# A change to a kernel

A Trainium2 kernel in raw Bass. Each change is traced through the code before it is run; then its result is given, and at the end why.

## The inputs

From the reference program:

~~~python
D_MODEL = 2048
BATCH = 1
SEQ = 256
DEPTH = 1
CHUNK = 64
PLE_DIM = 256
ATT_HEAD_DIM = 64
ATT_HEADS = D_MODEL // ATT_HEAD_DIM
ATT_KV_HEADS = ATT_HEADS // 8
WINDOW = 128
WIN_CHUNKS = WINDOW // CHUNK
ROPE_THETA = 10000.0
ATT_WIDTH = ATT_HEADS * ATT_HEAD_DIM
ATT_KV_WIDTH = ATT_KV_HEADS * ATT_HEAD_DIM
DN_KEY_DIM = 128
DN_VAL_DIM = 128
DN_HEADS = D_MODEL // DN_VAL_DIM
DN_QK_WIDTH = DN_HEADS * DN_KEY_DIM
DN_V_WIDTH = DN_HEADS * DN_VAL_DIM
DN_CONV_CH = 2 * DN_QK_WIDTH + DN_V_WIDTH
CONV_WIDTH = 4
D_FF = ((8 * D_MODEL + 3 * 256 - 1) // (3 * 256)) * 256
IN_SPLITS = (ATT_WIDTH, ATT_KV_WIDTH, ATT_KV_WIDTH, DN_QK_WIDTH, DN_QK_WIDTH, DN_V_WIDTH,
             DN_V_WIDTH, DN_HEADS, DN_HEADS, D_MODEL, D_MODEL)
IN_IS_VALUE = (False, False, True, False, False, True, False, False, False, False, False)
IN_WIDTH = sum(IN_SPLITS)
LN_EPS = 1e-5
RMS_EPS = 1e-6
L2_EPS = 1e-6
DEEPNORM_ALPHA = (2.0 * DEPTH) ** 0.25
~~~

The reference program's inputs, by name, type and shape:

~~~text
x: float32 [1, 256, 2048]
p: float32 [1, 1, 256, 256]
w_in: float32 [1, 2048, 14880]
b_in: float32 [1, 14880]
att_sinks: float32 [1, 32]
dn_conv_w: float32 [1, 4, 6144]
dn_a_log: float32 [1, 16]
dn_dt_bias: float32 [1, 16]
dn_norm_g: float32 [1, 128]
w_br_att: float32 [1, 2048, 2048]
w_br_dn: float32 [1, 2048, 2048]
w_out: float32 [1, 2048, 2048]
ln_mix_g: float32 [1, 2048]
ln_mix_b: float32 [1, 2048]
w_ffn_gate: float32 [1, 2048, 5632]
w_ffn_up: float32 [1, 2048, 5632]
w_ffn_down: float32 [1, 5632, 2048]
w_ple_gate: float32 [1, 2048, 2048]
b_ple_gate: float32 [1, 2048]
w_ple_proj: float32 [1, 256, 2048]
ln_ffn_g: float32 [1, 2048]
ln_ffn_b: float32 [1, 2048]
~~~

## The kernel

This version passes the check below. Parts that the changes do not touch are left out, as marked.

~~~python
from contextlib import ExitStack
import numpy as np
import concourse.bass as bass
from concourse import mybir
F32 = mybir.dt.float32
F32R = mybir.dt.float32r
I32 = mybir.dt.int32
ALU = mybir.AluOpType
ACT = mybir.ActivationFunctionType
AX = mybir.AxisListType
ds = bass.ds
P = 128
T = 256
TT = T // P
# ... lines 15 to 18 left out
HEADS = 16
PAIRS = HEADS // 2
# ... lines 21 to 25 left out
LN_EPS, RMS_EPS, L2_EPS = 1e-5, 1e-6, 1e-6
# ... lines 27 to 29 left out
LAST_AT = {1 + c * 54 // 30: c for c in range(31)}
# ... lines 31 to 53 left out
C_IDENT, C_CAUSAL = 0, 128
# ... lines 55 to 62 left out
C_KEEP = C_ONE + 8
C_CUM, C_ONES = C_KEEP, C_KEEP + 128
C_END = C_KEEP + 256
ONCE = {
    "scalar_setup": ("wdb_hi", "ealog", "bcol", "p_hi", "eneg", "yabs", "eabs", "eg", "kdecs"),
    "vector_setup": ("wdb_lo", "k_rot", "dbda_cols", "taps_in", "p_lo", "halves", "sinks_in", "dbda_rows", "dt_sum",
                     "graw", "gcol_in", "gsums_out", "pad_zero", "nbeg"),
    "tensor_setup": ("set_cols", "dbda", "dbda_t", "gsums", "k_cols"),
# ... lines 71 to 82 stand in the diff
def constants():
# ... lines 84 to 87 left out
    c[:, C_CAUSAL:C_CAUSAL + P] = np.where(i <= j, 0.0, -BIG)
# ... lines 89 to 117 left out
def build(nc, A, out):
    ctx = ExitStack()
    with ctx:
        at = [nc.sbuf_base + (-nc.sbuf_base) % 32]
        def place(name, shape, dtype=F32, where=None):
            size = 4
            for n in shape[1:]:
                size *= n
            size += -size % 32
            top = at if where is None else where
            if size >= 1024:
                top[0] += -top[0] % 512
            off = top[0]
            top[0] += size
            assert off + size <= nc.sbuf_usable_end, (name, off, size)
            return nc.alloc_sbuf_tensor_at(name, shape, dtype, offset=off)
# ... lines 134 to 148 left out
        cst = place("cst", [P, C_KEEP])
# ... lines 150 to 152 left out
        beta = place("beta", [P, TT, HEADS])
# ... lines 154 to 159 stand in the diff
        pl = place("pl", [P, 2, T], F32R)
        at[0] += -at[0] % 512
        ws_at = at[0]
        cq = place("cq", [P, 2, T])
        ck = place("ck", [P, 2, T])
# ... lines 165 to 167 left out
        G = place("G", [P, 4, P])
        Em = place("Em", [P, 4, P])
        AT = place("AT", [P, 4, P])
        Tm = place("Tm", [P, 4, P])
        Um = place("Um", [P, 4, P])
        tmp = place("tmp", [P, 4, P])
        QKT = place("QKT", [P, 4, P])
        bv = place("bv", [P, 4, P])
        kd = place("kd", [P, 2, P])
# ... lines 177 to 182 left out
        VU = place("VU", [P, 3, 4, 32])
# ... lines 184 to 190 left out
        pTE = place("pTE", [P, 512], where=o)
        pTO = place("pTO", [P, 512], where=o)
# ... lines 193 to 246 left out
        dense = ctx.enter_context(nc.psum_tensor("dense", [P, 4, 512], F32))
        C = ctx.enter_context(nc.psum_tensor("chain", [P, 4, 512], F32))
        sems = {}
        def sem(name):
            name = ONCE_OF[name][0] if name in ONCE_OF else name
            if name not in sems:
                sems[name] = ctx.enter_context(nc.semaphore(name))
            return sems[name]
        one = cst[:, C_ONE:C_ONE + 1]
        last_mask = cst[:, C_LAST:C_LAST + 64]
        def quadrant(q):
            return slice(32 * q, 32 * q + 32)
# ... lines 259 to 262 left out
        def four(m):
            return m.unsqueeze(1).to_broadcast([P, 4, P])
        def per_pair(m, p):
            return m[:, :, ds(2 * p, 2)].rearrange("p t h -> p h t")
        def by_head(m):
            return m.rearrange("p (h t) -> p h t", h=2)
        def each(m, n):
            return m.unsqueeze(2).to_broadcast([P, n, P])
        def flat(m):
            return m.rearrange("p a b -> p (a b)")
# ... lines 273 to 297 left out
        def _(sp):
# ... lines 299 to 373 left out
                sp.dma_start(out[0][t * P:(t + 1) * P, c], res[:, t, c]).then_inc(sem("stored"), 16)
# ... lines 375 to 380 stand in the diff
            b_in = A["b_in"][0]
# ... lines 382 to 399 left out
            def decay_in(p):
                for h in range(2):
                    pool.dma_start(G[:, 2 * h:2 * h + 2, :].rearrange("p t c -> p (t c)"),
                                   grow[2 * p + h:2 * p + h + 1].rearrange("o t c -> o (t c)").unsqueeze(1).to_broadcast(
                                       [1, P, T])).then_inc(sem("G_in"), 16)
            pool.wait_ge(sem("pad_zero"), due("pad_zero"))
            pool.memset(VU[:, 1], 0.0)
# ... lines 407 to 409 left out
            pool.memset(Um[:], 0.0).then_inc(sem("y_zero"), 1)
            def unit_blocks(p):
# ... lines 412 to 424 stand in the diff
                    pool.wait_ge(sem("qrot"), PAIRS + 1)
                    pool.wait_ge(sem("kvS"), PAIRS + 1)
                else:
                    pool.wait_ge(sem("gate_sum"), n - 1)
                pool.dma_start(gbias2[:, n % 2, :], b_in[GA + 512 * n:GA + 512 * n + 512].partition_broadcast(P)).then_inc(
# ... lines 430 to 435 stand in the diff
                gate_bias(n)
# ... lines 437 to 444 left out
        def _(pe):
# ... lines 446 to 479 left out
            def x_to_cols(b):
# ... lines 481 to 484 left out
                for k in range(2):
                    for t in range(TT):
                        tr = pe.transpose(C[:, b % 4, (2 * k + t) * P:(2 * k + t) * P + P],
                                          xrow[:, t, (2 * b + k) * P:(2 * b + k) * P + P], ident[:])
                tr.then_inc(sem("x_cols"), 1)
            pe.wait_ge(sem("kS_zero"), 1)
# ... lines 491 to 511 left out
            for k in range(2):
                for t in range(TT):
                    tr = pe.transpose(C[:, 3, (2 * k + t) * P:(2 * k + t) * P + P], prow[:, t, k * P:k * P + P], ident[:])
# ... lines 515 to 552 left out
            for g in range(KV):
                for t in range(TT):
# ... lines 555 to 575 stand in the diff
                tr.then_inc(sem("k_rows"), 1)
            def v_to_rows(p):
                pe.wait_ge(sem("silv"), p + 1)
                for h in range(2):
                    for t in range(TT):
                        tr = pe.transpose(C[:, 3, (2 * h + t) * P:(2 * h + t) * P + P], cv[:, h, t * P:t * P + P], ident[:])
                tr.then_inc(sem("v_rows"), 1)
            def q_to_rows(p):
                pe.wait_ge(sem("QKm"), p + 1)
                for x in range(4):
                    tr = pe.transpose(C[:, 1, x * P:x * P + P], cq[:, x // 2, (x % 2) * P:(x % 2) * P + P], ident[:])
                tr.then_inc(sem("q_rows"), 1)
            def inv_level(p, n):
# ... lines 589 to 594 stand in the diff
                for x in range(4):
                    if n < 5:
                        mm = pe.matmul(vu[:, :, x, :], Ym[:, x, :], VU[:, :, x, :], start=True, stop=True)
                    else:
                        mm = pe.matmul(vu[:, 0, x, :], Yz[:, 0, x, :], VU[:, 2, x, :], start=True, stop=True)
                mm.then_inc(sem("x_prod"), 1)
            def inv_last_y(p):
                pe.wait_ge(sem("t_rows"), p + 1)
                for x in range(4):
                    mm = pe.matmul(C[:, 2, x * CH:x * CH + CH], AT[:, x, :], Tm[:, x, 0:CH], start=True, stop=True)
                mm.then_inc(sem("y_prod"), 1)
            def inv_last_x(p):
                pe.wait_ge(sem("y_out"), nth("y_out", 6, p))
                pe.wait_ge(sem("u_other"), p + 1)
                pe.wait_ge(sem("q_eps"), p + 1)
                for x in range(4):
                    mm = pe.matmul(C[:, 1, x * CH:x * CH + CH], Yz[:, 1, x, :], Um[:, x, CH:P], start=True, stop=True)
                mm.then_inc(sem("xt_prod"), 1)
# ... lines 613 to 630 left out
                mm.then_inc(sem("o_prod"), 1)
# ... lines 632 to 639 left out
                pe.wait_ge(sem("qdec"), p + 1)
# ... lines 641 to 644 left out
                mm.then_inc(sem("o_prod"), 1)
            def o_to_cols(p):
                pe.wait_ge(sem("o_scaled"), p + 1)
                for x in range(4):
                    tr = pe.transpose(C[:, 1, x * P:x * P + P], tmp[:, x, :], ident[:])
                tr.then_inc(sem("o_cols"), 1)
            def att_q(i, chain):
# ... lines 652 to 654 left out
                for u in range(4):
                    tr = pe.transpose(C[:, 3, u * P:u * P + P], qr[:].rearrange("p h d -> p (h d)")[:, u * P:u * P + P], ident[:])
                tr.then_inc(sem("q_cols"), 1)
# ... lines 658 to 667 left out
                mm.then_inc(sem("scores"), 1)
# ... lines 669 to 681 stand in the diff
                        mm = pe.matmul(C[64 * b:64 * b + 64, 3, n * T:n * T + T], vS[:, n, :], m[:, b * T:b * T + T],
                                       start=True, stop=True)
# ... lines 684 to 702 stand in the diff
                    scan_s(p, att)
                elif k == 20:
                    scan_ks(p)
                elif k == 22:
# ... lines 707 to 712 stand in the diff
                elif k in (6, 8):
# ... lines 714 to 720 left out
            def mixer_turn(i, chain):
                pos = Pos(4 * U_LOOP, 32, i)
                for k in range(32):
                    s = k // 8
                    if k % 8 == 0:
                        if s == 0 and chain:
                            pe.wait_ge(sem("joined"), 4 * i - 1)
                        elif s == 1:
                            pe.wait_ge(sem("joined"), 4 * i) if chain else pe.wait_ge(sem("rows_out"), 5)
                        elif s == 2:
                            pe.wait_ge(sem("joined"), 4 * i + 1)
# ... lines 732 to 739 stand in the diff
                mixer_turn(i, True)
            for n in range(64):
                c = n // 16
                if n == 0:
                    pe.wait_ge(sem("joined"), 4 * PAIRS - 1)
                elif n == 16:
                    pe.wait_ge(sem("joined"), 4 * PAIRS)
                elif n % 16 == 0:
                    pe.wait_ge(sem("gate_sum"), c - 1)
# ... lines 749 to 754 stand in the diff
                    if c == 0 and k % 2 == 0:
# ... lines 756 to 761 left out
            def merged_to_cols(c):
                pe.wait_ge(sem("prod"), c + 5)
                for b in range(2 * c, 2 * c + 2):
                    if b >= 4:
                        pe.wait_ge(sem("m_lo"), b - 3)
                    for k in range(2):
                        for t in range(TT):
                            tr = pe.transpose(C[:, b % 4, (2 * k + t) * P:(2 * k + t) * P + P],
# ... lines 770 to 798 left out
            def h1_to_cols(b):
# ... lines 800 to 803 left out
                for k in range(2):
                    for t in range(TT):
                        tr = pe.transpose(dense[:, b % 2, (2 * k + t) * P:(2 * k + t) * P + P],
# ... lines 807 to 859 left out
        def _(act):
# ... lines 861 to 910 left out
            act.activation(kdecs[:], st[:, 6], ACT.Exp).then_inc(sem("kdecs"), 1)
            act.wait_ge(sem("k_cols"), due("k_cols"))
            act.wait_ge(sem("k_zero"), 1)
            for g in range(KV):
                c0 = (g % 2) * T
                act.activation(kTall[:, 2 * g, 64:192], C[:, 1 + g // 2, c0:c0 + 128],
                               ACT.Copy).then_inc(sem("kT_out"), 1)
                act.activation(kTall[:, 2 * g + 1, :], C[:, 1 + g // 2, c0 + 64:c0 + 256],
                               ACT.Copy).then_inc(sem("kT_out"), 1)
            def pad_in(i, s):
                for f in range(2):
                    if f == 0:
# ... lines 923 to 925 left out
                        elif not isinstance(i, int):
# ... lines 927 to 929 left out
                    r = act.activation(pad[:, f, 3:T + 3], dense[:, 2 * ((s + 1) % 2) + f, 0:T], ACT.Identity,
# ... lines 931 to 948 stand in the diff
                    for f in range(2):
                        r = act.activation(zb[:, f, :], dense[:, f, 0:T], ACT.Identity,
                                           bias=bcol[:, ds(48 + f + 2 * p, 1)])
                    r.then_inc(sem("evicted"), 1)
# ... lines 953 to 980 stand in the diff
                    act.wait_ge(sem("q_rows"), p + 1)
                    act.wait_ge(sem("k_sum"), p + 1)
                    for x in range(4):
                        r = act.activation(tmp[:, x, :], C[:, 1, x * P:x * P + P], ACT.Square, accum_out=row[:, 10, x:x + 1])
                    r.then_inc(sem("q_sum"), 1)
                    act.wait_ge(sem("q_sum"), p + 1)
                    act.activation(row[:, 7, :], row[:, 10, :], ACT.Identity, bias=epsc[:, 2:3],
                                   scale=RMS_EPS * P).then_inc(sem("q_eps"), 1)
                elif k == 6:
                    act.wait_ge(sem("joined"), 4 * p + 4)
                    act.activation(flat(tmp[:]), flat(zb[:]), ACT.Tanh, scale=0.5).then_inc(sem("tanh"), 1)
                elif k in (18, 21):
                    c = (k - 18) // 3
                    act.wait_ge(sem("w_prod"), nth("w_prod", c, p))
                    for h in range(2):
                        x = 2 * h + c
                        r = act.activation(w[:, c, h, :], C[:, 2, h * P:h * P + P], ACT.Copy, scale=row[:, 2, x:x + 1])
                    r.then_inc(sem("w_out"), 1)
                elif k in (20, 22):
# ... lines 1000 to 1005 stand in the diff
                                           accum_out=row[:, 6, x:x + 1])
                    if c == 1:
                        r.then_inc(sem("o_sum"), 1)
            def inverse_k(k, p):
                if k in (5, 7, 9, 11, 13):
                    n = (k - 5) // 2
# ... lines 1012 to 1017 stand in the diff
                        r = act.activation(Um[quadrant(q), :, quadrant(q + 1)],
                                           C[quadrant(q), 0, 0:P].rearrange("p (x c) -> p x c", x=4), ACT.Copy)
                    r.then_inc(sem("u_other"), 1)
            def att_k(k, i):
                if k == 5:
                    act.wait_ge(sem("q_cols"), i + 1)
                    act.activation(qT[:].rearrange("p n u c -> p u n c"),
                                   C[:, 3, :].rearrange("p (u n c) -> p u n c", u=4, n=2),
                                   ACT.Copy).then_inc(sem("qTc"), 1)
                elif k == 10:
                    act.wait_ge(sem("scores"), 2 * i + 2)
                    act.activation(flat(sO[:]), C[:, 3, :], ACT.Copy).then_inc(sem("sO"), 1)
                elif k in (11, 12):
# ... lines 1031 to 1033 left out
                    for r in range(4):
                        q = 4 * n + r
                        a = act.activation(m[:, r, :], m[:, r, :], ACT.Exp, bias=sm[:, 2, q:q + 1], scale=ATT_SCALE,
                                           accum_out=sm[:, 4, q:q + 1])
                    if n == 0:
                        act.activation(sm[:, 5, :], sm[:, 3, :], ACT.Exp).then_inc(sem("exps"), 1)
# ... lines 1040 to 1050 stand in the diff
                                   C[:, 3, :].rearrange("p (n u c) -> p u n c", n=2, u=4),
                                   ACT.Copy).then_inc(sem("att_out"), 1)
            def mixer_turn(i, chain):
                pos = Pos(4 * U_LOOP + LEAD, 32, i)
                for k in range(32):
# ... lines 1056 to 1071 stand in the diff
                act.wait_ge(sem("gate_sum"), n + 1)
                act.activation(gate_rows(n), gate_rows(n), ACT.Tanh, scale=0.5).then_inc(sem("gate"), 1)
            def merged_hi(b):
                act.wait_ge(sem("m_cols"), b + 1)
                act.activation(xh[:, 2 * b:2 * b + 2, :], two(C[:, b % 4, :]), ACT.Copy,
                               scale=0.5).then_inc(sem("m_hi"), 1)
            for n in range(64):
# ... lines 1079 to 1085 stand in the diff
                        act.wait_ge(sem("on"), 8)
                    m = bh[:, 2 * b:2 * b + 2, :]
                    act.activation(m.rearrange("p u (t c) -> p u t c", t=TT), att_cols(b),
                                   ACT.Copy).then_inc(sem("b_hi"), 1)
# ... lines 1090 to 1136 left out
            for n in range(72):
# ... lines 1138 to 1142 left out
                if n in (20, 36, 52, 71):
                    g = (20, 36, 52, 71).index(n)
                    act.wait_ge(sem("pgate"), g + 1)
                    act.activation(flat(pg[:, g % 2]), flat(pg[:, g % 2]), ACT.Tanh,
                                   scale=0.5).then_inc(sem("ptanh"), 1)
# ... lines 1148 to 1169 left out
        def _(dve):
# ... lines 1171 to 1315 left out
            def conv(i, k):
# ... lines 1317 to 1320 left out
                dst = (cq, ck, cv)[s][:, f, :]
                if n % 8 == 0:
                    dve.wait_ge(sem("evicted"), 4 * i + s + 1)
                    b0 = 2 * ((s + 1) % 2)
                    dve.tensor_tensor(pad[:, :, 3:T + 3], pad[:, :, 3:T + 3], dense[:, b0:b0 + 2, T:2 * T],
                                      ALU.add).then_inc(sem("joined"), 1)
# ... lines 1327 to 1332 left out
                if j == 0:
                    dve.tensor_scalar(dst, src, tap, None, ALU.mult).then_inc(sem(name), 1)
# ... lines 1335 to 1368 stand in the diff
                dve.tensor_tensor(Ym[:].rearrange("p x (q c) -> p x q c", q=4),
                                  Vt[:].unsqueeze(2).to_broadcast([P, 4, 4, 32]), level_mask(n),
                                  ALU.mult).then_inc(sem("y_out"), 1)
            def inverse_k(k, p):
                if k in (5, 7, 9, 11):
                    n = (k - 5) // 2
                    dve.wait_ge(sem("vu_out"), nth("vu_out", n, p))
                    level_matrix(p, n + 1, flat(VU[:, 0]))
                elif k == 13:
                    dve.wait_ge(sem("vu_out"), nth("vu_out", 4, p))
                    for q in range(0, 4, 2):
                        a = dve.transpose(Yz[quadrant(q + 1), 0, :, quadrant(q)], flat(VU[quadrant(q), 1]))
                    a.then_inc(sem("y_out"), 1)
                elif k == 14:
                    for q in range(2):
                        dve.transpose(Tm[quadrant(q), :, quadrant(q)], flat(VU[quadrant(q), 2]))
                elif k == 15:
                    dve.wait_ge(sem("x_prod"), nth("x_prod", 5, p))
                    dve.transpose(Tm[quadrant(1), :, quadrant(0)], C[quadrant(0), 0, 0:P]).then_inc(sem("t_rows"), 1)
            def chain_k(k, p):
                if k == 0:
                    dve.wait_ge(sem("tanh"), nth("tanh", 2, p))
                    dve.scalar_tensor_tensor(flat(cv[:]), flat(QKT[:]), 1.0, flat(cv[:]), ALU.add,
                                             ALU.mult).then_inc(sem("silv"), 1)
                elif k == 1:
                    dve.wait_ge(sem("E"), p + 1)
# ... lines 1395 to 1417 stand in the diff
                                             ALU.mult).then_inc(sem("silz"), 1)
                elif k == 4:
                    dve.wait_ge(sem("evicted"), 4 * p + 4)
                    dve.tensor_tensor(zb[:], zb[:], dense[:, 0:2, T:2 * T], ALU.add).then_inc(sem("joined"), 1)
                    inverse_root("length", row[:, 1, :], row[:, 4, :], p)
                    dve.tensor_tensor(row[:, 5, :], row[:, 4, :], row[:, 1, :], ALU.mult).then_inc(sem("k_len"), 1)
                elif k == FIRST:
                    dve.wait_ge(sem("packed"), p + 1)
# ... lines 1426 to 1428 left out
                    level_matrix(p, 0, flat(VU[:, 0]))
                elif k == 6:
                    dve.wait_ge(sem("k_len"), p + 1)
                    dve.wait_ge(sem("v_copied"), p + 1)
# ... lines 1433 to 1440 stand in the diff
                                      four_of(last_mask), ALU.mult).then_inc(sem("y_out"), 1)
                elif k == 17:
                    dve.wait_ge(sem("xt_prod"), p + 1)
                    dve.tensor_scalar(Um[0:CH, :, CH:P], C[0:CH, 1, 0:T].rearrange("p (x s) -> p x s", x=4), 1.0, None,
                                      ALU.mult).then_inc(sem("u_last"), 1)
                elif k == 19:
                    dve.wait_ge(sem("s_prod"), p + 1)
                    dve.tensor_scalar(flat(S[:]), C[:, 0, 0:T], 1.0, None, ALU.mult).then_inc(sem("state"), 1)
# ... lines 1449 to 1458 left out
                    dve.tensor_tensor(row[:, 8, :], row[:, 6, :], row[:, 7, :], ALU.add).then_inc(sem("o_eps"), 1)
                elif k == 23:
                    dve.wait_ge(sem("o_eps"), p + 1)
# ... lines 1462 to 1467 left out
                                             ALU.mult, ALU.mult).then_inc(sem("on"), 1)
            def att_k(k, i):
# ... lines 1470 to 1487 left out
                elif k in (12, 13):
# ... lines 1489 to 1491 left out
                    dve.tensor_tensor(sm[:, 6, c], sm[:, 4, c], sm[:, 5, c], ALU.add).then_inc(sem("row_sum"), 1)
                    dve.wait_ge(sem("row_sum"), 2 * i + n + 1)
                    dve.reciprocal(sm[:, 7, c], sm[:, 6, c]).then_inc(sem("row_inv"), 1)
                    dve.wait_ge(sem("row_inv"), 2 * i + n + 1)
                    m = (sE, sO)[n]
                    dve.tensor_tensor(m[:], m[:], sm[:, 7, c].unsqueeze(2).to_broadcast([P, 4, P]),
# ... lines 1498 to 1504 stand in the diff
                ts = flat(sO[:]).rearrange("p (h c) -> p h c", c=32)
                cos = cst[:, ds(C_COS + 32 * t, 32)].unsqueeze(1).to_broadcast([P, 16, 32])
                sin = cst[:, ds(C_SIN + 32 * t, 32)].unsqueeze(1).to_broadcast([P, 16, 32])
# ... lines 1508 to 1513 left out
                dve.tensor_tensor(qr[:, :, 32:64], tc[:, :, 1], ts[:, :, 0], ALU.add).then_inc(sem("qrot"), 1)
            def keys_values(i, j):
                if i >= 0 if isinstance(i, int) else True:
                    dve.wait_ge(sem("pv"), i + 1)
                for b in range(2):
                    R = slice(64 * b, 64 * b + 64)
                    dve.tensor_scalar(kS[R, b, :], kTall[R, ds(j, 1), :].rearrange("p o n -> p (o n)"), 1.0, None,
                                      ALU.mult)
                dve.tensor_scalar(vS[:], vall[:, ds(j, 1), :, :].rearrange("p o n d -> p (o n) d"), 1.0, None,
                                  ALU.mult).then_inc(sem("kvS"), 1)
            def mixer_turn(i, chain):
                pos = Pos(4 * U_LOOP + LEAD, 32, i)
# ... lines 1526 to 1531 stand in the diff
                        rotate(i, (i + 1) % PAIRS)
                    elif k == 21:
                        keys_values(i, (i + 1) % PAIRS)
                    qk_front(k, i)
                    conv(i, k)
# ... lines 1537 to 1543 stand in the diff
            rotate(-1, 0)
            keys_values(-1, 0)
            mixer_turn(0, False)
            with dve.Fori(1, PAIRS) as i:
# ... lines 1548 to 1552 left out
            def gate_sum(n):
                y = group_of(n, 4 * (U_GA if n < 4 else U_GB))
                dve.wait_ge(sem(f"bias_in{n % 2}"), 16 * (n // 2 + 1))
                if n == 0:
                    dve.wait_ge(sem("att_out"), PAIRS)
# ... lines 1558 to 1562 left out
            def att_gated(c):
# ... lines 1564 to 1566 left out
                dve.scalar_tensor_tensor(g, g, 1.0, y, ALU.add, ALU.mult).then_inc(sem("prod"), 1)
            def dn_gated(c):
# ... lines 1569 to 1571 left out
                dve.scalar_tensor_tensor(g, g, 1.0, y, ALU.add, ALU.mult).then_inc(sem("branch_d"), 1)
                dve.wait_ge(sem("branch_d"), c + 1)
                dve.wait_ge(sem("prod"), c + 1)
                dve.tensor_tensor(gate_rows(c), gate_rows(c), g, ALU.add).then_inc(sem("prod"), 1)
# ... lines 1576 to 1579 left out
                                         ALU.subtract).then_inc(sem("m_lo"), 1)
# ... lines 1581 to 1588 stand in the diff
                    dve.tensor_tensor(bl[:, 2 * b:2 * b + 2, :].rearrange("p u (t c) -> p u t c", t=TT), att_cols(b),
# ... lines 1590 to 1775 left out
~~~

## The check

Each version is built for the chip and then run in the instruction-level simulator with its race detector on. The run must end, and the outputs must be finite and agree with the reference within bounds. A version can fail by a data race, a semaphore race, a deadlock, NaN or inf, wrong values, a read of memory that it has not written, or a refusal by the build. The simulator fills memory that was never written with NaN and refuses most reads of bytes that still belong to an earlier tile.

## Change 1, to the kernel above

~~~diff
--- before.py
+++ after.py
@@ -71,12 +71,16 @@
 }
 ONCE_OF = {name: (kind, n + 1) for kind, names in ONCE.items() for n, name in enumerate(names)}
 FIRST = 32
+STAGE = {0: 0, 1: 1, 2: 2, 3: 3, 6: 4, 7: 5, 8: 6, 10: 8, 20: 18, 21: 19, 22: 20, 23: 21, 24: 22, 25: 23, 28: 26, 29: 27}
+LEVEL = {0: FIRST, 2: 5, 4: 7, 6: 9, 8: 11, 11: 13, 12: 14, 13: 15, 15: 16, 16: 17}
 def stage_at(k):
-    return k if k < 4 else k - 3 if k >= 19 else k - 2 if 6 <= k < 18 else FIRST if k == 5 else None
+    return STAGE.get(k)
+def level_at(k):
+    return LEVEL.get(k)
 def due(name, v=1):
     return ONCE_OF[name][1] if name in ONCE_OF else v
 SERIES = {"tanh": (0, 4), "y_out": (0, 7), "x_prod": (0, 6), "vu_out": (0, 5), "w_prod": (0, 2), "w_out": (0, 2),
-          "o_prod": (0, 2), "length": (0, 11), "rms": (0, 11)}
+          "o_prod": (0, 2), "length": (0, 3), "rms": (0, 3)}
 def nth(name, n, p):
     first, count = SERIES[name]
     return count * p + n - first + 1
@@ -154,6 +158,7 @@
         kdecs = place("kdecs", [P, TT, HEADS])
         gneg = place("gneg", [P, TT, HEADS])
         row = place("row", [P, 16, 4])
+        power = place("power", [P, 4])
         ghalf = place("ghalf", [P, 1])
         sinks = place("sinks", [P, PAIRS, 8])
         ph = place("ph", [P, 2, T], F32R)
@@ -375,6 +380,7 @@
             sp.wait_ge(sem("stored"), 16 * 2 * TT)
         @block.gpsimd
         def _(pool):
+            pool.memset(power[:], -0.5)
             pool.memset(kS[:], 0.0).then_inc(sem("kS_zero"), 1)
             pool.memset(kTall[:].rearrange("p (g t) n -> p g t n", t=TT)[:, :, 0, 0:64], 0.0).then_inc(sem("k_zero"), 1)
             pool.memset(vall[:].rearrange("p (g t) n d -> p g t n d", t=TT)[0:64, :, 0, 0, :], 0.0).then_inc(sem("v_zero"), 1)
@@ -412,13 +418,28 @@
                 if p:
                     pool.wait_ge(sem("u_last"), p)
                 pool.tensor_copy(VU[:, 2], four_of(cst[:, C_UNIT:C_UNIT + 32])).then_inc(sem("seed"), 1)
+            def power_of(name, ready, x, y, p):
+                pool.wait_ge(sem(ready), p + 1)
+                pool.tensor_tensor(y, x, power[:], ALU.pow).then_inc(sem(f"{name}_power"), 1)
+            def causal(p):
+                pool.wait_ge(sem("G_in"), 32 * p + 32)
+                if p:
+                    pool.wait_ge(sem("ATc"), p)
+                    pool.wait_ge(sem("QKm"), p)
+                pool.tensor_tensor(Em[:], G[:], four(cst[:, C_CAUSAL:C_CAUSAL + P]), ALU.add).then_inc(sem("am"), 1)
+            pool.wait_ge(sem("kS_zero"), 1)
             decay_in(0)
+            unit_blocks(0)
+            causal(0)
             for p in range(PAIRS):
-                unit_blocks(p)
+                power_of("length", "k_eps", row[:, 1, :], row[:, 4, :], p)
                 if p + 1 < PAIRS:
+                    pool.wait_ge(sem("egb"), p + 1)
                     pool.wait_ge(sem("am"), p + 1)
-                    pool.wait_ge(sem("egb"), p + 1)
                     decay_in(p + 1)
+                    causal(p + 1)
+                    unit_blocks(p + 1)
+                    power_of("rms", "o_eps", row[:, 8, :], row[:, 9, :], p)
             def gate_bias(n):
                 if n < 2:
                     pool.wait_ge(sem("att_out"), PAIRS)
@@ -430,6 +451,8 @@
                     sem(f"bias_in{n % 2}"), 16)
             for n in range(6):
                 gate_bias(n)
+                if n == 3:
+                    power_of("rms", "o_eps", row[:, 8, :], row[:, 9, :], PAIRS - 1)
             pool.wait_ge(sem("b_lo"), 8)
             pool.dma_start(res[:], A["x"][0].rearrange("(t p) n -> p t n", p=P)).then_inc(sem("res_in"), 16)
             for n in range(6, 8):
@@ -555,21 +578,20 @@
                     tr = pe.transpose(C[:, 1 + g // 2, (2 * (g % 2) + t) * P:(2 * (g % 2) + t) * P + P],
                                       krot[:, t, g].rearrange("p a d -> p (a d)"), ident[:])
             tr.then_inc(sem("k_cols"), 1)
-            def kk_qk(p):
-                pe.wait_ge(sem("silk"), p + 1)
-                if not isinstance(p, int) or p:
-                    pe.wait_ge(sem("on"), p)
+            def kk(p):
                 for x in range(4):
                     c = slice((x % 2) * P, (x % 2) * P + P)
                     mm = pe.matmul(C[:, 0, x * P:x * P + P], ck[:, x // 2, c], ck[:, x // 2, c], start=True, stop=True)
                 mm.then_inc(sem("KK"), 1)
+            def qk(p):
                 pe.wait_ge(sem("silq"), p + 1)
-                pe.wait_ge(sem("am"), p + 1)
+                pe.wait_ge(sem("ATc"), p + 1)
                 for x in range(4):
                     c = slice((x % 2) * P, (x % 2) * P + P)
                     mm = pe.matmul(C[:, 1, x * P:x * P + P], ck[:, x // 2, c], cq[:, x // 2, c], start=True, stop=True)
                 mm.then_inc(sem("QKp"), 1)
             def k_to_rows(p):
+                pe.wait_ge(sem("silk"), p + 1)
                 for h in range(2):
                     for t in range(TT):
                         tr = pe.transpose(C[:, 2, (2 * h + t) * P:(2 * h + t) * P + P], ck[:, h, t * P:t * P + P], ident[:])
@@ -589,6 +611,7 @@
                 pe.wait_ge(sem("y_out"), nth("y_out", n, p))
                 if n == 0:
                     pe.wait_ge(sem("seed"), p + 1)
+                    pe.wait_ge(sem("beside"), p + 1)
                 if n:
                     pe.wait_ge(sem("vu_out"), nth("vu_out", n - 1, p))
                 vu = C[:, 0, 0:384].rearrange("p (v x c) -> p v x c", v=3, x=4)
@@ -669,13 +692,13 @@
             def att_turn(i, n):
                 pe.wait_ge(sem("prob"), 2 * i + n + 1)
                 if n == 1:
-                    pe.wait_ge(sem("pTE"), i + 1)
+                    pe.wait_ge(sem("p_cols"), 2 * i + 1)
                 m = sE if n == 0 else sO
                 for r in range(4):
                     tr = pe.transpose(C[:, 3, r * P:r * P + P], m[:, r, :], ident[:])
-                tr.then_inc(sem(f"pt{n}"), 1)
+                tr.then_inc(sem("p_turned"), 1)
             def att_pv(i):
-                pe.wait_ge(sem("pTO"), i + 1)
+                pe.wait_ge(sem("p_cols"), 2 * i + 2)
                 for n in range(2):
                     m = pTE if n == 0 else pTO
                     for b in range(2):
@@ -684,19 +707,11 @@
                 mm.then_inc(sem("pv"), 1)
             def chain_stage(k, p, att):
                 if k == 0:
-                    kk_qk(p)
-                elif k == 1:
-                    k_to_rows(p)
+                    qk(p)
                 elif k == 2:
                     v_to_rows(p)
                 elif k == 4:
                     q_to_rows(p)
-                elif k in (5, 7, 9, 11, 13, 15):
-                    inv_level(p, (k - 5) // 2)
-                elif k == 16:
-                    inv_last_y(p)
-                elif k == 17:
-                    inv_last_x(p)
                 elif k in (18, 21):
                     scan_w(p, (k - 18) // 3)
                 elif k == 19:
@@ -707,6 +722,18 @@
                     scan_o(p)
                 elif k == 26:
                     o_to_cols(p)
+            def level_stage(k, p):
+                if k in (5, 7, 9, 11, 13, 15):
+                    inv_level(p, (k - 5) // 2)
+                elif k == 16:
+                    inv_last_y(p)
+                elif k == 17:
+                    inv_last_x(p)
+            def key_stage(k, i):
+                if k == 28:
+                    k_to_rows(i)
+                elif k == 29:
+                    kk(i)
             def att_stage(k, i, chain):
                 if k == 5:
                     att_q(i, chain)
@@ -732,8 +759,10 @@
                         elif s == 3:
                             pe.wait_ge(sem("joined"), 4 * i + 2)
                     cols_quarter(pos, k, k % 8, 2 * ((s + 1) % 2))
+                    key_stage(k, i)
                     if chain:
                         chain_stage(stage_at(k), i - 1, True)
+                        level_stage(level_at(k), i - 1)
                     att_stage(k - ATT_LAG, i, chain)
             mixer_turn(0, False)
             with pe.Fori(1, PAIRS) as i:
@@ -749,6 +778,7 @@
                 rows_quarter(Pos(4 * U_GA), n, n % 16, 16, 2 * ((c + 1) % 2), xh, xl)
                 if n in LAST_AT:
                     chain_stage(stage_at(LAST_AT[n]), PAIRS - 1, False)
+                    level_stage(level_at(LAST_AT[n]), PAIRS - 1)
             for c in range(4):
                 pe.wait_ge(sem("gate_sum"), c + 3) if c < 2 else pe.wait_ge(sem("prod"), c - 1)
                 for k in range(16):
@@ -931,18 +961,35 @@
                                        bias=bcol[:, ds(16 * s + f + 2 * i, 1)])
                 r.then_inc(sem("evicted"), 1)
             def qk_front(k, i):
-                if k == 26:
-                    act.wait_ge(sem("conv0"), 2 * i + 2)
-                    act.activation(flat(Em[:]), flat(cq[:]), ACT.Tanh, scale=0.5).then_inc(sem("tanh"), 1)
-                elif k == 27:
-                    act.wait_ge(sem("conv1"), 2 * i + 2)
-                    act.activation(flat(AT[:]), flat(ck[:]), ACT.Tanh, scale=0.5).then_inc(sem("tanh"), 1)
-                elif k == 31:
+                if k == 12:
                     act.wait_ge(sem("am"), i + 1)
                     for x in range(4):
                         h, t = x // 2, x % 2
                         r = act.activation(Em[:, x, :], Em[:, x, :], ACT.Exp, bias=gneg[:, t, ds(h + 2 * i, 1)])
                     r.then_inc(sem("E"), 1)
+                elif k == 18:
+                    act.wait_ge(sem("conv0"), 2 * i + 2)
+                    act.activation(flat(tmp[:]), flat(cq[:]), ACT.Tanh, scale=0.5).then_inc(sem("tanh"), 1)
+                elif k == 25:
+                    act.wait_ge(sem("conv1"), 2 * i + 2)
+                    act.activation(flat(AT[:]), flat(ck[:]), ACT.Tanh, scale=0.5).then_inc(sem("tanh"), 1)
+                elif k == 29:
+                    act.wait_ge(sem("k_rows"), i + 1)
+                    for x in range(4):
+                        r = act.activation(w[:, x // 2, x % 2, :], C[:, 2, x * P:x * P + P], ACT.Square,
+                                           accum_out=row[:, 0, x:x + 1])
+                    r.then_inc(sem("k_sum"), 1)
+                elif k == 31:
+                    if isinstance(i, int):
+                        act.wait_ge(sem("y_zero"), 1)
+                    act.wait_ge(sem("ATc"), i + 1)
+                    for q in range(4):
+                        R = quadrant(q)
+                        r = act.activation(VU[R, 0], AT[R, :, R], ACT.Copy)
+                    r.then_inc(sem("packed"), 1)
+                    for q in range(0, 4, 2):
+                        r = act.activation(VU[quadrant(q), 1], AT[quadrant(q), :, quadrant(q + 1)], ACT.Copy, scale=-1.0)
+                    r.then_inc(sem("beside"), 1)
             def chain_k(k, p):
                 if k == 0:
                     act.wait_ge(sem("quarter_done"), 4 * U_LOOP + 32 + 32 * p)
@@ -953,28 +1000,12 @@
                     act.wait_ge(sem("conv2"), 2 * p + 2)
                     act.activation(flat(QKT[:]), flat(cv[:]), ACT.Tanh, scale=0.5).then_inc(sem("tanh"), 1)
                 elif k == 1:
-                    act.wait_ge(sem("k_rows"), p + 1)
-                    for x in range(4):
-                        r = act.activation(tmp[:, x, :], C[:, 2, x * P:x * P + P], ACT.Square, accum_out=row[:, 0, x:x + 1])
-                    r.then_inc(sem("k_sum"), 1)
                     act.wait_ge(sem("G_in"), 32 * p + 32)
                     act.activation(qd[:], G[:].rearrange("p (h t) c -> p h t c", t=TT)[:, :, 1, :],
                                    ACT.Exp).then_inc(sem("egb"), 1)
                 elif k == 2:
                     act.activation(k1[:], ck[:, :, P:T], ACT.Copy).then_inc(sem("k1"), 1)
-                elif k == 14:
-                    act.wait_ge(sem("vu_out"), nth("vu_out", 4, p))
-                    for q in range(4):
-                        R = quadrant(q)
-                        act.activation(Um[R, :, R], VU[R, 2], ACT.Copy)
                 elif k == 3:
-                    act.wait_ge(sem("ATc"), p + 1)
-                    for q in range(4):
-                        R = quadrant(q)
-                        r = act.activation(VU[R, 0], AT[R, :, R], ACT.Copy)
-                    for q in range(0, 4, 2):
-                        r = act.activation(VU[quadrant(q), 1], AT[quadrant(q), :, quadrant(q + 1)], ACT.Copy, scale=-1.0)
-                    r.then_inc(sem("packed"), 1)
                     act.wait_ge(sem("v_rows"), p + 1)
                     act.activation(flat(bv[:]), C[:, 3, :], ACT.Copy, scale=0.5).then_inc(sem("v_copied"), 1)
                 elif k == 5:
@@ -1000,6 +1031,8 @@
                     c = (k - 20) // 2
                     act.wait_ge(sem("o_prod"), nth("o_prod", c, p))
                     act.wait_ge(sem("silz"), p + 1)
+                    if not isinstance(p, int):
+                        act.wait_ge(sem("silq"), p + 2)
                     for h in range(2):
                         x = 2 * h + c
                         r = act.activation(tmp[:, x, :], C[:, 3, x * P:x * P + P], ACT.Square, scale=float(P) ** -0.5,
@@ -1012,6 +1045,11 @@
                     act.wait_ge(sem("x_prod"), nth("x_prod", n, p))
                     act.activation(VU[:].rearrange("p v x c -> p (v x c)"), C[:, 0, 0:384],
                                    ACT.Copy).then_inc(sem("vu_out"), 1)
+                elif k == 14:
+                    act.wait_ge(sem("vu_out"), nth("vu_out", 4, p))
+                    for q in range(4):
+                        R = quadrant(q)
+                        act.activation(Um[R, :, R], VU[R, 2], ACT.Copy)
                 elif k == 15:
                     act.wait_ge(sem("t_rows"), p + 1)
                     for q in range(0, 4, 2):
@@ -1040,11 +1078,11 @@
                     else:
                         a.then_inc(sem("exps"), 1)
                 elif k == 13:
-                    act.wait_ge(sem("pt0"), i + 1)
-                    act.activation(pTE[:], C[:, 3, :], ACT.Copy).then_inc(sem("pTE"), 1)
+                    act.wait_ge(sem("p_turned"), 2 * i + 1)
+                    act.activation(pTE[:], C[:, 3, :], ACT.Copy).then_inc(sem("p_cols"), 1)
                 elif k == 14:
-                    act.wait_ge(sem("pt1"), i + 1)
-                    act.activation(pTO[:], C[:, 3, :], ACT.Copy).then_inc(sem("pTO"), 1)
+                    act.wait_ge(sem("p_turned"), 2 * i + 2)
+                    act.activation(pTO[:], C[:, 3, :], ACT.Copy).then_inc(sem("p_cols"), 1)
                 elif k == 15:
                     act.wait_ge(sem("pv"), i + 1)
                     act.activation(qbuf[:, ds(i, 1), :].rearrange("p o (u n c) -> p (o u) n c", u=4, n=2),
@@ -1056,16 +1094,15 @@
                     split(pos, k)
                     if chain:
                         chain_k(stage_at(k), i - 1)
-                        if k == 31:
-                            act.wait_ge(sem("on"), i)
                     if k in (9, 17, 25):
                         pad_in(i, k // 8 - 1)
                     att_k(k - ATT_LAG, i)
                     qk_front(k, i)
                     if chain:
-                        inverse_k(stage_at(k), i - 1)
+                        inverse_k(level_at(k), i - 1)
+                if chain:
+                    act.wait_ge(sem("on"), i)
             mixer_turn(0, False)
-            act.wait_ge(sem("y_zero"), 1)
             with act.Fori(1, PAIRS) as i:
                 mixer_turn(i, True)
             def gate_tanh(n):
@@ -1079,7 +1116,7 @@
                 split(Pos(4 * U_GA + LEAD), n)
                 if n in LAST_AT:
                     chain_k(stage_at(LAST_AT[n]), PAIRS - 1)
-                    inverse_k(stage_at(LAST_AT[n]), PAIRS - 1)
+                    inverse_k(level_at(LAST_AT[n]), PAIRS - 1)
                 if n >= 56:
                     b = n - 56
                     if b == 0:
@@ -1335,34 +1372,39 @@
                 else:
                     dve.scalar_tensor_tensor(dst, src, tap, dst, ALU.mult, ALU.add).then_inc(sem(name), 1)
             def qk_front(k, i):
-                if k in (27, 28):
-                    th, dst, name = ((Em, cq, "silq"), (AT, ck, "silk"))[k - 27]
-                    dve.wait_ge(sem("tanh"), nth("tanh", k - 27, i))
+                if k in (19, 26):
+                    n = (19, 26).index(k)
+                    th, dst, name = ((tmp, cq, "silq"), (AT, ck, "silk"))[n]
+                    dve.wait_ge(sem("tanh"), nth("tanh", n, i))
                     dve.scalar_tensor_tensor(flat(dst[:]), flat(th[:]), 1.0, flat(dst[:]), ALU.add,
                                              ALU.mult).then_inc(sem(name), 1)
-                elif k == 29:
-                    dve.wait_ge(sem("G_in"), 32 * i + 32)
-                    dve.wait_ge(sem("silq"), i + 1)
-                    dve.tensor_tensor(Em[:], G[:], four(cst[:, C_CAUSAL:C_CAUSAL + P]), ALU.add).then_inc(sem("am"), 1)
+                elif k == 30:
+                    dve.wait_ge(sem("k_sum"), i + 1)
+                    dve.tensor_scalar(row[:, 1, :], row[:, 0, :], 4 * L2_EPS, None, ALU.add).then_inc(sem("k_eps"), 1)
+                    dve.wait_ge(sem("k_eps"), i + 1)
+                    dve.reciprocal(row[:, 3, :], row[:, 1, :]).then_inc(sem("k_inv"), 1)
+                    dve.wait_ge(sem("k_inv"), i + 1)
+                    dve.tensor_tensor(by_head(row[:, 2, :]), per_pair(beta, i), by_head(row[:, 3, :]),
+                                      ALU.mult).then_inc(sem("b_scale"), 1)
+                elif k == 31:
+                    dve.wait_ge(sem("KK"), i + 1)
+                    dve.wait_ge(sem("E"), i + 1)
+                    dve.wait_ge(sem("b_scale"), i + 1)
+                    for x in range(4):
+                        a = dve.scalar_tensor_tensor(out=AT[:, x, :], in0=C[:, 0, P * x:P * x + P], scalar=row[:, 2, x:x + 1],
+                                                     in1=Em[:, x, :], op0=ALU.mult, op1=ALU.mult)
+                    a.then_inc(sem("ATc"), 1)
+                    dve.tensor_tensor(kd[:], C[:, 2, :].rearrange("p (h t c) -> p h t c", h=2, t=TT)[:, :, 0, :],
+                                      each(kdecs[:, 0, ds(2 * i, 2)], 2), ALU.mult).then_inc(sem("kdec"), 1)
             def inverse_root(name, x, y, p):
-                def step():
-                    made[0] += 1
-                    return sem(name)
-                def made_so_far():
-                    dve.wait_ge(sem(name), nth(name, made[0] - 1, p))
-                made = [0]
                 h = row[:, 12, :]
-                dve.tensor_scalar(h.bitcast(I32), x.bitcast(I32), 1, None, ALU.arith_shift_right).then_inc(step(), 1)
-                made_so_far()
-                dve.tensor_scalar(y.bitcast(I32), h.bitcast(I32), -1.0, 1597463007.0, ALU.mult, ALU.add).then_inc(step(), 1)
-                for _ in range(3):
-                    made_so_far()
-                    dve.tensor_tensor(h, y, y, ALU.mult).then_inc(step(), 1)
-                    made_so_far()
-                    dve.scalar_tensor_tensor(h, h, -0.5, x, ALU.mult, ALU.mult).then_inc(step(), 1)
-                    made_so_far()
-                    dve.scalar_tensor_tensor(y, h, 1.5, y, ALU.add, ALU.mult).then_inc(step(), 1)
-                made_so_far()
+                dve.wait_ge(sem(f"{name}_power"), p + 1)
+                dve.tensor_tensor(h, y, y, ALU.mult).then_inc(sem(name), 1)
+                dve.wait_ge(sem(name), nth(name, 0, p))
+                dve.scalar_tensor_tensor(h, h, -0.5, x, ALU.mult, ALU.mult).then_inc(sem(name), 1)
+                dve.wait_ge(sem(name), nth(name, 1, p))
+                dve.scalar_tensor_tensor(y, h, 1.5, y, ALU.add, ALU.mult).then_inc(sem(name), 1)
+                dve.wait_ge(sem(name), nth(name, 2, p))
             def level_matrix(p, n, v):
                 dve.transpose(flat(Vt[:]), v).then_inc(sem("v_turned"), 1)
                 dve.wait_ge(sem("v_turned"), 5 * p + n + 1)
@@ -1395,23 +1437,6 @@
                     dve.wait_ge(sem("QKp"), p + 1)
                     dve.wait_ge(sem("silv"), p + 1)
                     dve.tensor_tensor(flat(QKT[:]), C[:, 1, :], flat(Em[:]), ALU.mult).then_inc(sem("QKm"), 1)
-                    dve.wait_ge(sem("k_sum"), p + 1)
-                    dve.tensor_scalar(row[:, 1, :], row[:, 0, :], 4 * L2_EPS, None, ALU.add).then_inc(sem("k_eps"), 1)
-                    dve.wait_ge(sem("k_eps"), p + 1)
-                    dve.reciprocal(row[:, 3, :], row[:, 1, :]).then_inc(sem("k_inv"), 1)
-                    dve.wait_ge(sem("k_inv"), p + 1)
-                    dve.tensor_tensor(by_head(row[:, 2, :]), per_pair(beta, p), by_head(row[:, 3, :]),
-                                      ALU.mult).then_inc(sem("b_scale"), 1)
-                elif k == 2:
-                    dve.wait_ge(sem("KK"), p + 1)
-                    dve.wait_ge(sem("b_scale"), p + 1)
-                    for x in range(4):
-                        a = dve.scalar_tensor_tensor(out=AT[:, x, :], in0=C[:, 0, P * x:P * x + P], scalar=row[:, 2, x:x + 1],
-                                                     in1=Em[:, x, :], op0=ALU.mult, op1=ALU.mult)
-                    a.then_inc(sem("ATc"), 1)
-                    dve.wait_ge(sem("k_sum"), p + 1)
-                    dve.tensor_tensor(kd[:], C[:, 2, :].rearrange("p (h t c) -> p h t c", h=2, t=TT)[:, :, 0, :],
-                                      each(kdecs[:, 0, ds(2 * p, 2)], 2), ALU.mult).then_inc(sem("kdec"), 1)
                 elif k == 8:
                     dve.wait_ge(sem("tanh"), nth("tanh", 3, p))
                     dve.scalar_tensor_tensor(flat(zb[:]), flat(tmp[:]), 1.0, flat(zb[:]), ALU.add,
@@ -1433,8 +1458,6 @@
                     dve.tensor_tensor(bv[:], bv[:], each(row[:, 5, :], 4), ALU.mult).then_inc(sem("bv"), 1)
                     dve.wait_ge(sem("egb"), p + 1)
                     dve.tensor_tensor(qd[:], cq[:, :, P:T], qd[:], ALU.mult).then_inc(sem("qdec"), 1)
-                elif k == 7:
-                    dve.wait_ge(sem("qdec"), p + 1)
                 elif k == 16:
                     dve.wait_ge(sem("y_prod"), p + 1)
                     dve.tensor_tensor(Yz[:, 1, :, 0:CH], C[:, 2, 0:T].rearrange("p (x s) -> p x s", x=4),
@@ -1498,7 +1521,7 @@
                                       ALU.mult).then_inc(sem("prob"), 1)
             def rotate(i, j):
                 if i >= 0 if isinstance(i, int) else True:
-                    dve.wait_ge(sem("pt1"), i + 1)
+                    dve.wait_ge(sem("p_turned"), 2 * i + 2)
                 t = j % TT
                 q = qbuf[:, ds(j, 1), :].rearrange("p o (h c) -> p (o h) c", c=32)
                 tc = flat(sE[:]).rearrange("p (h c) -> p h c", c=32)
@@ -1526,6 +1549,7 @@
                 for k in range(32):
                     split(pos, k)
                     if chain:
+                        chain_k(level_at(k), i - 1)
                         chain_k(stage_at(k), i - 1)
                     att_k(k - ATT_LAG, i)
                     if k == 20:
@@ -1537,7 +1561,7 @@
                     if k == 31:
                         conv(i, 32)
                     if chain:
-                        inverse_k(stage_at(k), i - 1)
+                        inverse_k(level_at(k), i - 1)
             dve.wait_ge(sem("kT_out"), 8)
             dve.wait_ge(sem("v_moved"), 48)
             dve.wait_ge(sem("kS_zero"), 1)
@@ -1581,8 +1605,9 @@
             for n in range(64):
                 split(Pos(4 * U_GA + LEAD), n)
                 if n in LAST_AT:
+                    chain_k(level_at(LAST_AT[n]), PAIRS - 1)
                     chain_k(stage_at(LAST_AT[n]), PAIRS - 1)
-                    inverse_k(stage_at(LAST_AT[n]), PAIRS - 1)
+                    inverse_k(level_at(LAST_AT[n]), PAIRS - 1)
                 if n >= 56:
                     b = n - 56
                     dve.wait_ge(sem("b_hi"), b + 1)
~~~

### Trace

1. Hunks, in order.
- Schedule: `STAGE` and `LEVEL` replace the old formula, and `SERIES` sets length and rms to 3 steps.
- SBUF: new `power` [P,4], 32 bytes.
- Pool: `power` memset, `power_of`, `causal` (now writes `Em`, increments `am`), reordered pair loop, last rms power after `gate_bias(3)`.
- PE: `kk_qk` split. `k_to_rows` (bank 2) and `kk` (bank 0) move to k=28, 29 of the pair's own turn. `beside` wait added. `pt*`/`pT*` merge into `p_turned`/`p_cols`.
- ACT: q tanh uses `tmp`. The key norm uses `w` as scratch at k=29. `VU` packing moves to k=31. The `Um` copy moves to `inverse_k`.
- DVE: `k_eps`, `b_scale`, `ATc`, `kd` move to k=30, 31. Newton starts from the Pool power. The `qdec` wait is removed.

2. Do the maps cover every stage? Chain stages 0-6, 8, 18-24, 26, 27 are in `STAGE`. FIRST, 5, 7, 9, 11, 13-17 are in `LEVEL`. Stage 7 only held the removed wait. DVE's stages 16 and 17 sit in `chain_k`, which is called with `level_at(k)`; ACT's 14 moved to the function called with it. `LAST_AT` has c=0..30, so the last pair reaches 29:27. Complete.

3. Semaphore counts.
- tanh per pair: k=18 (0), k=25 (1), next turn stage 0 (2), stage 6 (3). In turn i, pair i-1's numbers 2 and 3 come at k=0 and 8, before pair i's 0 and 1. This matches `nth`.
- `p_turned` gets two per turn from PE; waits are 2i+1, 2i+2, and `rotate` 2i+2. `p_cols` is incremented by ACT only.
- `joined`: turn 0 gives 3, later turns 4 with zb first, so 4i-1, 4i, 4i+1, 4i+2 hold.
- length: one square, one scale, one update, three increments, each waited.

4. Pool loop by hand. Before the loop: `decay_in(0)`, `unit_blocks(0)`, `causal(0)` after `G_in`>=32, so `am`=1. At p=0, length waits `k_eps`>=1 (turn 0, k=30), which needs no Pool work beyond `am`=1. Then `egb`>=1 (turn 1, k=1), DMA of G for pair 1, `causal(1)` after `ATc`>=1 and `QKm`>=1 (turn 1, DVE stage 1). ACT's `act.wait_ge(sem("am"), i + 1)` is at k=12. `unit_blocks(1)` waits `u_last`>=1 (k=16), and rms(0) waits `o_eps`>=1 before DVE's final Newton use. Then length(1) waits `k_eps`>=2 (k=30). No cycle. The middle trip p=3 shifts these by three.

5. Last trip. p=7 runs length(7) only; rms(7) follows `gate_bias(3)`, which waits `gate_sum`>=2. DVE needs rms(7) about n=46 (c=25). PE at n=48 also waits `gate_sum`>=2. Is the second gate sum issued by DVE before n=46? Its call site is left out. The PE quarter it sums ends at n=31, which leaves room, but the point stays open.

6. `Em`. Writer `causal(p+1)` waits `ATc` and `QKm` at p+1, the two readers of the previous contents. ACT exponentiates after `am`; DVE reads after `E`. G is rewritten only after `am` and `egb`. In-loop ordering closes. The first write now comes before turn 0's convolutions. Could `Em` overlay a setup buffer still being read? The overlay lines are left out; G and `Um` of the same workspace were already written at this point.

7. `tmp`. ACT k=18 writes after `conv0`>=2i+2, which DVE issues after silz (k=10), the last earlier reader. The Square writes at stages 20, 22 (k=22, 24) wait `silq`>=p+2=i+1, exactly the DVE read at k=19. For the last pair p is an int and no such q tanh exists. The next turn's Square comes after `act.wait_ge(sem("on"), i)`.

8. `w` as scratch. Written at ACT k=29 after `k_rows`>=i+1. PE issues `k_to_rows` after its scans at k=20-24, and the Trainium skill's TensorE page says matmuls complete in program order, so the scans' reads of `w` are over.

9. PSUM banks. `k_to_rows` waits `silk`>=i+1, a DVE increment at k=26, after DVE's state read of bank 0 (k=21) and its o_eps chain, which follows ACT's `o_sum` and so ACT's bank 2 reads. Thus `kk` with no wait of its own is covered by the transpose before it. In bank 2, DVE's `kd` follows ACT's Square through `k_sum`. In bank 1, `qk` waits `ATc`>=p+1, which DVE issues after `on` of the previous pair. Bank 0's next use, `inv_level` at k=2, waits `y_out`, later than ATc on DVE.

10. `VU` and `AT`. AT's tanh value is read by silk on DVE; ATc overwrites it after `KK`, which follows `silk`. `packed` covers `VU[:,0]` for DVE; PE waits `beside` and `seed` for the rest. The `y_zero` wait moves into turn 0 before the first packing. The pair's old VU users end before `u_last` or before DVE reaches ATc.

11. Removed `qdec` wait. It stood just before conv0 rewrites `cq` at k=9. Now the qd multiply reads `cq` at k=8 and conv0 writes it later on the same queue, with the `joined` add between. The skill calls VectorE strict FIFO and its stale case is read-after-write; what orders this write-after-read here is DVE's own wait for that `joined` add, which is issued after the multiply and so covers it. PE's `q_to_rows` read is covered by `evicted`: ACT evicts at k=9 after waiting `q_rows` at k=7.

12. Row slots. Row 2 is rewritten at k=30, after ACT's w scaling, through `k_sum`. Rows 1 and 4 keep pair i until stage 4 next turn; DVE waits `length_power` before squaring row 4. Rows 8 and 9 match `power_of("rms")`.

13. `pow` on Pool: SBUF fp32, [P,4], no PSUM. Inputs are positive through epsilon, and one Newton step refines them. `power` is set first, and the `kS_zero` wait is on the next memset of the same queue. The Trainium skill does not say whether this ALU operation is accepted on GpSimd. Space grows 32 bytes before a 512 alignment.

14. Attention in bank 3. `scan_o` moves one k earlier (23 to 22, 25 to 24). ATT_LAG and the scan waits are left out; `rotate` at k=20 waiting on `p_turned` bounds the lag to 7. A lag of 7 would put ACT's att_out after stage 20 at k=22. Open, but not shown to fail.

15. Weighing: no printed line shows a fault. The riskiest new access is the early Pool write of `Em`, closed in the loop by `pool.wait_ge(sem("QKm"), p)`; the remaining risks are its setup overlay, the attention lag, the `gate_sum` placement and whether `pow` is accepted on GpSimd. The forecast is that it should pass.

Verdict before the run: it passes the check (chance of passing: 69 in 100).

### Result

The version passed the check. It also gave the right result on a Trainium2 chip.

## Why change 1 passed

A near version deadlocked:

~~~text
DeadlockException: Deadlock detected!
simulate(): machine quiescent with 9 timeline(s) still parked — deadlock:
  Core 0: DVE waits for an instruction of its own.
  The program has branches, so an instruction said to be still to come may never run.
  Core 0: DVE is stuck at I-10148 (EventSemaphore, just before kernel.py:1409): qdec (Sem188) is 0 and must be >= 1. DVE I-10200 (TensorTensor, kernel.py:1460) would add 1, but comes 26 instructions after this wait, on the same engine; 1 more instruction would add to it.
[cut]
~~~

From that version to this one:

~~~diff
--- before.py
+++ after.py
@@ -1459,6 +1459,4 @@
                     dve.wait_ge(sem("egb"), p + 1)
                     dve.tensor_tensor(qd[:], cq[:, :, P:T], qd[:], ALU.mult).then_inc(sem("qdec"), 1)
-                elif k == 7:
-                    dve.wait_ge(sem("qdec"), p + 1)
                 elif k == 16:
                     dve.wait_ge(sem("y_prod"), p + 1)
~~~

The riskiest place is DVE's `chain_k`, now called twice per k: `chain_k(level_at(k), i - 1)`, then `chain_k(stage_at(k), i - 1)`. A branch therefore runs at each k where either map gives its number. `STAGE` runs stage 6, which increments `qdec`, at k=8; `LEVEL` has `4: 7`.

The near version kept `elif k == 7:` with `dve.wait_ge(sem("qdec"), p + 1)`. That wait would be met at k=4, before the increment it needs, which comes later on the same in-order queue. The message says this: `qdec` "is 0 and must be >= 1", and I-10200 "comes 26 instructions after this wait, on the same engine". The value 1 means p=0, likely the first loop trip. The other parked timelines likely follow from this one.

The kernel before the change was protected by its single map: `k - 2` put stage 6 at k=8 and stage 7 at k=9.

Deleting the branch also removes a fence before conv0 rewrites `cq` at k=9. The `qd` multiply reads `cq` earlier on DVE, and before conv0 writes `cq` DVE waits for its own `joined` add, which is issued after the multiply and so covers that read. PE's own `pe.wait_ge(sem("qdec"), p + 1)` remains. The deciding rule, that a wait must not precede its only producer on one queue, comes from the code and the message.

The trace in hindsight. The forecast was right. Step 11 decided it: the removed wait is not needed for `cq`. It did not see that keeping the wait would hang, because `LEVEL` reaches stage 7 at k=4.

Step 2 is false at "18-24, 26, 27 are in `STAGE`": the values there are 18 to 23, then 26 and 27. It is also false at "Stage 7 only held the removed wait": PE's `inv_level` and both `inverse_k` functions act at 7. Step 14 is false at "(23 to 22, 25 to 24)": PE calls `scan_o` only at stage 22, which moves from 25 to 24, and stage 20, which moves from 23 to 22, is `scan_ks`.

Steps 5, 6, 13 and 14 left doubts on unprinted lines or an unstated rule. The check settles the `gate_sum` placement, the `Em` overlay and the attention lag for the simulator; the build and chip run settle that `pow` on Pool is accepted here.

To carry over. When a change splits one stage map into two and sends the same dispatch function through both, list for each engine every branch that either map reaches, and check that each wait still comes after its producer when both are on one queue.
